# A change to a kernel

A Trainium2 kernel in Tile. Each change is traced through the code before it is run; then its result is given, and at the end why.

## The inputs

From the reference program:

~~~python
D_MODEL = 1024
BATCH = 1
SEQ = 1024
DEPTH = 2
N_A_LAYERS = DEPTH // 2
N_B_LAYERS = DEPTH - N_A_LAYERS
GDN_HEADS = 8
GDN_DK = 128
GDN_DV = 128
GDN_KDIM = GDN_HEADS * GDN_DK
GDN_VDIM = GDN_HEADS * GDN_DV
QKV_DIM = 2 * GDN_KDIM + GDN_VDIM
GDN_PROJ_DIM = QKV_DIM + GDN_VDIM + 2 * GDN_HEADS
CONV_WIDTH = 4
CHUNK = 64
SB_HEADS = 8
SB_DH = D_MODEL // SB_HEADS
SB_DIM = SB_HEADS * SB_DH
Q_BLOCK = 128
D_FF = -(-8 * D_MODEL // (3 * 256)) * 256
EPS = 1e-6
kernel_name = "yoco_gated_deltanet_stick_breaking"
_drawn_inputs = setup_inputs
def setup_inputs(seed: int = 0) -> dict:
    key = jax.random.key(seed)
    ks = jax.random.split(key, 17)
    f32 = jnp.float32
    def dense(k, shape, fan_in, scale=1.0):
        return jax.random.normal(k, shape, f32) * (scale * fan_in ** -0.5)
    def gain(k, shape):
        return 1.0 + 0.02 * jax.random.normal(k, shape, f32)
    out_scale = (2 * DEPTH) ** -0.5
    x = jax.random.normal(ks[0], (BATCH, SEQ, D_MODEL), f32)
    attn_norm = gain(ks[1], (DEPTH, D_MODEL))
    ffn_norm = gain(ks[2], (DEPTH, D_MODEL))
    gdn_w_in = dense(ks[3], (N_A_LAYERS, D_MODEL, GDN_PROJ_DIM), D_MODEL)
    gdn_conv_w = jax.random.normal(ks[4], (N_A_LAYERS, CONV_WIDTH, QKV_DIM), f32) * CONV_WIDTH ** -0.5
    gdn_a_log = jnp.log(jax.random.uniform(ks[5], (N_A_LAYERS, GDN_HEADS), f32, 1.0, 16.0))
    dt = jnp.exp(jax.random.uniform(ks[6], (N_A_LAYERS, GDN_HEADS), f32,
                                    math.log(1e-3), math.log(1e-1)))
    gdn_dt_bias = dt + jnp.log(-jnp.expm1(-dt))
    gdn_o_gain = gain(ks[7], (N_A_LAYERS, GDN_DV))
    gdn_w_out = dense(ks[8], (N_A_LAYERS, GDN_VDIM, D_MODEL), GDN_VDIM, out_scale)
    kv_norm = gain(ks[9], (D_MODEL,))
    w_kv = dense(ks[10], (D_MODEL, 2 * SB_DIM), D_MODEL)
    k_gain = gain(ks[11], (SB_DH,))
    sb_w_q = dense(ks[12], (N_B_LAYERS, D_MODEL, SB_DIM), D_MODEL)
    sb_q_gain = gain(ks[13], (N_B_LAYERS, SB_DH))
    sb_w_out = dense(ks[14], (N_B_LAYERS, SB_DIM, D_MODEL), SB_DIM, out_scale)
    ffn_w_gu = dense(ks[15], (DEPTH, D_MODEL, 2 * D_FF), D_MODEL)
    ffn_w_down = dense(ks[16], (DEPTH, D_FF, D_MODEL), D_FF, out_scale)
    return {"x": x, "attn_norm": attn_norm, "ffn_norm": ffn_norm,
            "gdn_w_in": gdn_w_in, "gdn_conv_w": gdn_conv_w, "gdn_a_log": gdn_a_log,
            "gdn_dt_bias": gdn_dt_bias, "gdn_o_gain": gdn_o_gain, "gdn_w_out": gdn_w_out,
            "kv_norm": kv_norm, "w_kv": w_kv, "k_gain": k_gain,
            "sb_w_q": sb_w_q, "sb_q_gain": sb_q_gain, "sb_w_out": sb_w_out,
            "ffn_w_gu": ffn_w_gu, "ffn_w_down": ffn_w_down}
def setup_inputs(seed=0):
    import zlib
    import numpy as np
    out = dict(_drawn_inputs(seed))
    spreads = {}
    factors = {'attn_norm': 5.203,
     'ffn_norm': 4.965,
     'gdn_o_gain': 8.0,
     'kv_norm': 23.269,
     'k_gain': 22.451,
     'sb_q_gain': 22.782}
    for name, (base, spread) in spreads.items():
        noise = np.random.default_rng([zlib.crc32(name.encode()), seed]).standard_normal(out[name].shape)
        drawn = base * np.exp(spread * noise) if base else spread * noise
        out[name] = __import__('jax').numpy.asarray(drawn.astype(out[name].dtype))
    for name, factor in factors.items():
        out[name] = (out[name] * factor).astype(out[name].dtype)
    return out
~~~

## The kernel

This version passes the check below. Parts that the changes do not touch are left out, as marked.

~~~python
# ... lines 1 to 4 stand in the diff
from concourse.masks import make_identity
from concourse._compat import with_exitstack
F32 = mybir.dt.float32
F32R = mybir.dt.float32r
U8 = mybir.dt.uint8
AF = mybir.ActivationFunctionType
ALU = mybir.AluOpType
AX = mybir.AxisListType
PSUM = bass.MemoryType.PSUM
DRAM = bass.MemoryType.DRAM
P = 128
# ... lines 16 to 38 left out
):
    nc = tc.nc
    act, dve, pool, pe, sp = nc.scalar, nc.vector, nc.gpsimd, nc.tensor, nc.sync
    x2, out2 = x[0], out[0]
    S, D = x2.shape
    NT = S // P
    KT = D // P
    H = gdn_a_log.shape[1]
    CW = gdn_conv_w.shape[1]
    NU = gdn_conv_w.shape[2] // P
    FF = ffn_w_down.shape[1]
    NF = FF // P
    HB = S // 2
    NTH = NT // 2
    DK = P
    def pool_(name, bufs=1, space=None):
# ... lines 55 to 57 left out
    main = pool_("main")
    pu = pool_("pu", 3, PSUM)
    pi = pool_("pi", 5, PSUM)
    dpool = pool_("dpool", 1, DRAM)
    def u_tile():
        return pu.tile([P, HB], F32, tag="u", name="ups")
    def i_tile(shape=(P, 4, P)):
        return pi.tile(list(shape), F32, tag="i", name="ips")
    def n_tile(shape=(P, S)):
        return main.tile(list(shape), F32, tag="n", name="n", bufs=4)
    def x_tile(dt=F32R):
        return main.tile([P, HB], dt, tag="x", name="x", bufs=4 * KT)
# ... lines 70 to 79 left out
    def split(raw, tag, bufs, shape=None, where=None):
        shape = list(raw.shape) if shape is None else shape
        where = main if where is None else where
        hi = where.tile(shape, F32R, tag=tag, name=tag + "h", bufs=bufs)
        lo = where.tile(shape, F32R, tag=tag, name=tag + "l", bufs=bufs)
        act.copy(hi, raw)
        dve.tensor_tensor(lo, raw, hi, op=ALU.subtract)
        return hi, lo
    def raw_tile(shape):
        return main.tile(shape, F32, tag="raw", name="raw", bufs=3)
    def col_raw(w2, c0):
        raw = raw_tile([P, KT, P])
        sp.dma_start(raw, w2[:, c0 : c0 + P].rearrange("(kt p) c -> p kt c", p=P))
        return raw
    def col_unit(w2, c0, gain=None):
        raw = col_raw(w2, c0)
# ... lines 96 to 101 left out
        raw = raw_tile([P, D])
        sp.dma_start(raw, w2[r * P : (r + 1) * P, :])
        return split(raw, tag, bufs, where=where)
# ... lines 105 to 110 left out
        for kt in range(KT):
# ... lines 112 to 125 left out
        def __init__(self, units, load, ahead=2):
# ... lines 127 to 135 left out
    def run(gen):
        for _ in gen:
            pass
# ... lines 139 to 157 left out
    class Norm:
        def __init__(self, gain, odd_act=True):
            self.gain, self.odd_act, self.xT, self.hn, self.todo = gain, odd_act, [], [], []
        def tile(self, ht):
            n = n_tile()
            ss = main.tile([P, 1], F32, tag="nss", name="nss", bufs=4)
            act.activation(n, ht, AF.Square, scale=float(D) ** -0.5, accum_out=ss)
            (pool if self.odd_act else dve).tensor_scalar(ss, ss, EPS, None, op0=ALU.add)
            power = pool.tensor_tensor(ss, ss, mhalf[:, 0:1], op=ALU.pow)
            if self.odd_act and len(self.hn) % 2:
                act.activation(n, ht, AF.Copy, scale=ss)
            else:
                self.behind = (power, dve.tensor_scalar(n, ht, ss, None, op0=ALU.mult))
            self.hn.append(n)
        def half(self, n=KT):
            if not self.todo:
                self.xT.append([])
                self.todo, self.hn = [(self.hn, kt) for kt in range(KT)], []
            for hn, kt in self.todo[:n]:
                ps = i_tile()
                for j in range(NTH):
                    pe.transpose(ps[:, j, :], hn[j][:, kt * P : (kt + 1) * P], ident)
                xh, xl = x_tile(), x_tile()
                psf = ps.rearrange("p a b -> p (a b)")
                if self.gain is None:
                    act.copy(xh, psf)
                    dve.tensor_tensor(xl, psf, xh, op=ALU.subtract)
                else:
                    g = self.gain[:, kt : kt + 1]
                    act.activation(xh, psf, AF.Copy, scale=g)
                    dve.scalar_tensor_tensor(xl, psf, g, xh, op0=ALU.mult, op1=ALU.subtract)
                self.xT[-1].append((xh, xl))
            self.todo = self.todo[n:]
        def row(self, t, nh, ht):
            if nh == 1:
                self.tile(ht)
            k = (MIXER_ROWS if self.gain is not None else FFN_ROWS).get(2 * t + nh, 0)
            if k:
                self.half(k)
# ... lines 197 to 212 left out
    def out_load(oT, hd, n=S):
        raw = raw_tile([P, S])
        sp.dma_start(raw[:, :n], oT[hd][:, :n])
        return raw
    def out_hid(oT, heads, raws=None, last=None):
# ... lines 218 to 220 left out
        for hf in range(2):
            for parts, raw in zip(hid, raws):
                src = raw[:, hf * HB : (hf + 1) * HB]
                if last is not None and hf == 1 and parts is hid[-1]:
                    src = last
# ... lines 226 to 230 left out
    def out_rows(w2, heads, hp=None):
# ... lines 232 to 240 left out
    def add_into(acc):
        fresh = not acc
        def put(t, nh, ps):
            if fresh:
                if nh == 0:
                    acc.append([])
                acc[t].append(x_tile(F32))
                act.copy(acc[t][nh], ps)
            else:
                dve.tensor_tensor(acc[t][nh], acc[t][nh], ps, op=ALU.add)
        return put
    def add_rows(acc, src):
        def put(t, nh, ps):
            add(t, nh, ps)
            if nh == 0:
                rows[0] = n_tile()
                sp.dma_start(rows[0][:, :D], src[t * P : (t + 1) * P, :])
            pool.tensor_tensor(acc[t][nh], acc[t][nh], rows[0][:, nh * HB : (nh + 1) * HB], op=ALU.add)
        add, rows = add_into(acc), [None]
        return put
    def final_put(acc, h, done):
        def put(t, nh, ps):
            hs = h[t][:, nh * HB : (nh + 1) * HB]
            dve.tensor_tensor(hs, hs if acc is None else acc[t][nh], ps, op=ALU.add)
            done(t, nh, h[t])
        return put
    NW = 10
# ... lines 268 to 273 left out
                self.t[t] = self.hp.tile([P, D], F32, tag="W", name="h", bufs=NW)
            return self.t[t]
    def keep_rows(norm, dst):
        def done(t, nh, ht):
            if nh == 1:
                sp.dma_start(dst[t * P : (t + 1) * P, :], ht)
            norm.row(t, nh, ht)
        return done
    def parts_of(src, hi, lo):
        act.copy(hi, src)
        dve.tensor_tensor(lo, src, hi, op=ALU.subtract)
        return hi, lo
    class PairNorm(Norm):
        def __init__(self, gain, hp):
            super().__init__(gain)
            self.hp = hp
            self.X = {n: [None] * 4 for n in ("11", "21", "T1", "T2", "T3", "T4", "22")}
            self.raw, self.nhalf = {}, 0
        def x2(self, dt=F32R):
            return self.hp.tile([P, HB], dt, tag="x2", name="x2", bufs=NX2)
        def columns(self, hn, kt):
            ps = i_tile()
            for j in range(NTH):
                pe.transpose(ps[:, j, :], hn[j][:, kt * P : (kt + 1) * P], ident)
            return ps.rearrange("p a b -> p (a b)")
        def parts(self, name, j, src, tile_=None):
# ... lines 300 to 353 stand in the diff
             4: it.c21, 3: it.c12}[p](ps)
    def triple(ps, a, b, start, stop):
        (ah, al), (bh, bl) = a, b
        pe.matmul(ps, ah, bh, start=start, stop=False, skip_group_check=True)
        pe.matmul(ps, ah, bl, start=False, stop=False, skip_group_check=True)
        pe.matmul(ps, al, bh, start=False, stop=stop, skip_group_check=True)
    def ffn(norm, rows, w_gu, w_down, hp, done, after=None, sizes=(1, 2, 2, 2, 2, 2)):
        X = norm.X
        NPAIR = NF // 2
        def W(dt=F32):
            return hp.tile([P, 2, 4, P], dt, tag="W", name="w", bufs=NW)
        def mw(dt=F32R):
            return main.tile([P, 2, 4, P], dt, tag="w", name="w", bufs=4)
        def ev():
# ... lines 368 to 374 stand in the diff
                self.i, self.w, self.sg = i, {}, None
            def load_u(self):
                self.u = col_raw(w_gu, FF + self.i * P).rearrange("p (a b) c -> p a b c", a=2)
            def load_g(self):
# ... lines 379 to 411 stand in the diff
            def c11(self, ps):
                self.sg = n_tile()
                s = self.sg[:, 0:HB]
                dve.tensor_tensor(s, self.t1, ps, op=ALU.add)
                act.activation(s, s, AF.Silu)
            def u2(self, ps):
                self.t2 = ev()
                act.copy(self.t2, ps)
            def p5(self, ps):
                pass
            def u3(self, ps, c):
                self.t3 = ev()
                act.copy(self.t3, ps)
                dve.tensor_tensor(self.t3, self.t3, c, op=ALU.add)
            def c21(self, ps):
                s = self.sg[:, 0:HB]
                dve.tensor_tensor(s, s, ps, op=ALU.mult)
                hid[self.i] = self.sg[:, :S].rearrange("p (c b x) -> p c b x", b=2, x=P)
            def c12(self, ps):
                s = self.sg[:, HB:S]
                dve.tensor_tensor(s, self.t2, ps, op=ALU.add)
                act.activation(s, s, AF.Silu)
# ... lines 434 to 451 stand in the diff
            s = W()
# ... lines 453 to 480 stand in the diff
            gs.append(list(range(q0, q0 + n)))
            q0 += n
        NB_ = 4 * len(gs)
        h = Rows(hp)
        wd = [{} for _ in gs]
        tiles, hA, hB = {}, {}, {}
# ... lines 487 to 493 stand in the diff
            def __init__(self, gi, q):
                self.gi, self.q, self.w = gi, q, {}
                wd[gi][q] = self.w
            def load(self):
                self.r = [raw_tile([P, 2, HB]) for _ in range(2)]
                for k in range(2):
                    r0 = (2 * self.q + k) * P
                    sp.dma_start(self.r[k].rearrange("p a b -> p (a b)"), w_down[r0 : r0 + P, :])
            def sums(self):
                r = self.r
                self.src = {11: r[0][:, 0], 12: r[0][:, 1], 21: r[1][:, 0], 22: r[1][:, 1]}
                if self.gi == 0:
                    return
                t, s = (W().rearrange("p a b c -> p a (b c)") for _ in range(2))
                pool.tensor_tensor(t[:, 0], r[0][:, 1], r[0][:, 0], op=ALU.subtract)
                pool.tensor_tensor(t[:, 1], r[1][:, 1], t[:, 0], op=ALU.subtract)
                pool.tensor_tensor(s[:, 0], r[1][:, 1], r[0][:, 1], op=ALU.subtract)
                pool.tensor_tensor(s[:, 1], r[1][:, 0], t[:, 1], op=ALU.subtract)
                self.src = {1: r[0][:, 0], 2: r[1][:, 0], 3: r[1][:, 1], 5: t[:, 0], 6: t[:, 1], 7: s[:, 0],
                            4: s[:, 1]}
            def split(self, *ps):
                for p in ps:
                    self.w[p] = parts_of(self.src[p], wd_tile(self.gi), wd_tile(self.gi))
        rights = {(gi, k): Right(gi, q) for gi, g in enumerate(gs) for k, q in enumerate(g)}
        def right(gi, k, what, *a):
            r = rights.get((gi, k))
            if r is not None:
                getattr(r, what)(*a)
        def hid_load(b):
            if b >= NB_:
                return
            gi, c = divmod(b, 4)
            g = gs[gi]
            if gi == 0:
                hA[b] = [mw().rearrange("p a b x -> p (a b) x")]
# ... lines 529 to 550 stand in the diff
        class Block:
            KA = {1: 0, 2: 1, 5: 2, 6: 3}
            KB = {7: 0, 4: 1, 3: 2}
            def __init__(self, b):
                self.b = b
                self.gi, self.c = divmod(b, 4)
            def plain(self, p):
                odd, nh = p // 10 - 1, p % 10 - 1
                ps = u_tile() if odd == nh else i_tile((P, HB))
                t, w = hA[self.b][0], wd[0][gs[0][0]]
# ... lines 561 to 567 stand in the diff
                    if p in self.KA:
# ... lines 569 to 583 stand in the diff
            def finish(self, odd, nh):
                if self.gi == len(gs) - 1:
                    finish(2 * self.c + odd, nh)
            def e1(self, ps):
                self.into(ps, 0, 0)
            def c11(self, ps):
# ... lines 590 to 600 stand in the diff
                self.finish(1, 0)
            def c12(self, ps):
                self.into(ps, 0, 1)
                self.finish(0, 1)
        got = {}
        def finish(t, nh):
            got[t] = got.get(t, 0) + 1
            if after is None:
                done(t, nh, h[t])
            elif got[t] == 2:
                done(t, 1, h[t])
                after.tile(h[t])
        units = [Unit(i) for i in range(NF)]
        blocks = [Block(b) for b in range(NB_)]
        items = units + blocks
        pend = []
# ... lines 617 to 791 stand in the diff
    oT0 = dpool.tile([H, P, S], F32, name="oT0")
    gcd = dpool.tile([H, S], F32, name="gcd")
    with tc.tile_pool(name="gdn", bufs=1) as gp:
        HALVES = {"et": 3, "kd": 3, "tmp": 3, "sz": 3, "tm": 1, "ot": 1}
        def half(tag):
            return gp.tile([P, 4, P], F32, tag=tag, name=tag, bufs=HALVES.get(tag, 2))
        def y_tile():
            return gp.tile([P, S], F32, tag="y", name="y", bufs=7)
        xs = [y_tile() for _ in range(NT)]
        def load_x(t):
            sp.dma_start(xs[t], x2[t * P : (t + 1) * P, :])
        load_x(0)
        NR1 = CW * NU
        vec1, vec2 = (half("gb")[:, 0, :] for _ in range(2))
        sp.dma_start(vec1[0:NR1], gdn_conv_w[0].rearrange("w (u p) -> (w u) p", p=P))
        rows2 = []
        for src in (attn_norm, ffn_norm, kv_norm, gdn_o_gain, k_gain, sb_q_gain):
            ap = src if len(src.shape) == 1 else src.rearrange("a b -> (a b)")
            rows2.append(ap.rearrange("(r p) -> r p", p=P))
        offs, r0 = [], 0
        for i, ap in enumerate(rows2):
            if i % 2 == 0:
                load_x(1 + i // 2)
            sp.dma_start(vec2[r0 : r0 + ap.shape[0]], ap)
# ... lines 816 to 829 left out
        units = [(hd, n) for hd in range(H) for n in "kvqz"]
# ... lines 831 to 841 left out
        g_ffn = [gain_cols(1, j, KT) for j in range(2)]
        g_kv = gain_cols(2, 0, KT)
        g_k = gain_cols(4, 0, 1)
        norm = Norm(g_attn[0], False)
        xT = norm.xT
        for t in range(NTH):
            norm.tile(xs[t])
# ... lines 849 to 858 left out
        k0 = split(raw0, "w", 4)
        la = Lookahead(units[1:], lambda u: col_unit(wi, (first[u[1]] + u[0]) * P), 1)
        for t in range(NTH, NT):
            norm.tile(xs[t])
# ... lines 863 to 873 left out
        BB = 16
# ... lines 875 to 920 left out
        def small(tag, bufs=4):
# ... lines 922 to 1105 left out
        pend, last_og = [], [None]
# ... lines 1107 to 1111 left out
            og = main.tile([P, 4, P], F32, tag="og", name="og")
# ... lines 1113 to 1133 left out
        act.activation(sp2, sp2, AF.Exp, scale=-1.0)
# ... lines 1135 to 1167 left out
        groups = [(0, 1), (2, 3), (4, 5), (6, 7)]
        acc = []
        def filler():
            yield from unit_steps(len(units) - 1)
            w2 = gdn_w_out[0]
            ws = out_rows(w2, groups[0][:1])
            raws = [out_load(oT0, hd) for hd in groups[0]]
            yield from unit_steps(1)
            hid = out_hid(oT0, groups[0], raws)
            ws += out_rows(w2, groups[0][1:])
            for i in range(3):
                steps = down_steps(hid, ws, add_rows(acc, x2) if i == 2 else add_into(acc))
                if i < 2:
                    out, steps = with_next(steps, out_hid, oT0, groups[i + 1])
                yield from steps
                if i < 2:
                    hid, ws = out[0], out_rows(w2, groups[i + 1])
        fill = filler()
# ... lines 1186 to 1188 left out
        for k, it in enumerate(items):
            streams = [(scan_steps(*it), SCAN), (part(fill, 2 * UNIT), 2 * UNIT)]
            if k + 1 < len(items):
                streams.append((next_steps(k + 1), PREP))
            else:
                streams.append((late(), 4 * UNIT))
# ... lines 1195 to 1218 stand in the diff
        tc.keep_in_program_order(act.preload_act_table_set("natural_log_exp_and_others"))
        def sb_tile(tag, nm):
            return ap_.tile([P, S], F32R, tag=tag, name=nm, bufs=4 if tag != "v" else 3)
        posts, clock = [], [0]
        POST, SCALE, BACK = 3000, 2000, 3000
        def post(delay, fn, *args):
            posts.append((clock[0] + delay, fn, args))
            posts.sort(key=lambda p: p[0])
        def with_posts(gen):
            for cost in gen:
                clock[0] += cost
                yield cost
                while posts and posts[0][0] <= clock[0]:
                    _, fn, args = posts.pop(0)
                    yield fn(*args)
        def flush():
            while posts:
                _, fn, args = posts.pop(0)
# ... lines 1237 to 1243 left out
            sq = main.tile([P, 4, P], F32, tag="og", name="sq")
# ... lines 1245 to 1252 left out
        def q_take(hd):
            hi, lo = sb_tile("q", "qh"), sb_tile("q", "ql")
            ss = ap_.tile([P, NT], F32, tag="ssq", name="ssq", bufs=2)
            f = f_tile(hd)
            def norm(hf):
# ... lines 1258 to 1266 left out
        def k_take(hd):
            f = f_tile(hd)
            hi, lo = sb_tile("k", "kh"), sb_tile("k", "kl")
            qkv[hd, "k"] = (hi, lo)
            def norm(hf):
# ... lines 1272 to 1276 left out
            def scale(hf, tps, ss):
# ... lines 1278 to 1394 left out
        src = {"q": (sb_w_q[0], 0, g_attn[1]), "k": (w_kv, 0, g_kv), "v": (w_kv, H, g_kv)}
        units = [(hd, n) for hd in range(H) for n in "kqv"]
# ... lines 1397 to 1399 left out
        def head_all(hd):
# ... lines 1401 to 1404 left out
            for take in takes:
                last = hd == H - 1 and take is takes[-1]
# ... lines 1407 to 1411 left out
        groups = [(0, 1), (2, 3), (4, 5), (6, 7)]
        acc = []
        def tail():
            g0, g1 = groups[:2]
            w2 = sb_w_out[0]
# ... lines 1417 to 1419 left out
            hid = out_hid(oT1, g0, raws)
            ws += out_rows(w2, g0[1:])
            yield 0
            ws1 = []
            def with_rows(steps):
                for i, cost in enumerate(steps):
                    yield cost
                    if i == 4:
                        ws1.extend(row_unit(w2, hd, tag, 4, ap_) for hd, tag in zip(g1, "kq"))
            out, steps = with_next(down_steps(hid, ws, add_into(acc)), out_hid, oT1, g1)
            yield from with_rows(steps)
            yield from down_steps(out[0], ws1, add_rows(acc, hsp))
        fill = tail()
        run(qkv_steps(0))
        flush()
        for hd in range(H):
            if hd + 1 < H:
                merge((sb_steps(hd), ATT), (qkv_steps(hd + 1), QKV))
            else:
                flush()
                merge((sb_steps(hd), ATT), (part(fill, 3 * UNIT), 3 * UNIT))
# ... lines 1441 to 1450 stand in the diff
def kernel(**inputs):
    import numpy as _np
    import concourse.bacc as _bacc
    import concourse.tile as _tile
    from concourse import mybir as _mybir
    from concourse.bass_utils import run_bass_kernel_spmd as _run
    nc = _bacc.Bacc("TRN2", target_bir_lowering=False, num_devices=1)
    arrays, args = {}, []
    for name in _INS:
        a = _np.ascontiguousarray(inputs[name])
        arrays[f"in_{name}_dram"] = a
        args.append(nc.dram_tensor(f"in_{name}_dram", a.shape, _mybir.dt.from_np(a.dtype), kind="ExternalInput").ap())
    for i, (shape, dtype) in enumerate(_OUTS):
        dt = _mybir.dt.from_np(_np.dtype(dtype))
        args.append(nc.dram_tensor(f"out_{i}_dram", shape, dt, kind="ExternalOutput").ap())
# ... lines 1466 to 1468 left out
    got = tuple(r.results[0][f"out_{i}_dram"] for i in range(len(_OUTS)))
    return got[0]
~~~

## The check

Each version is built for the chip and then run in the instruction-level simulator with its race detector on. The run must end, and the outputs must be finite and agree with the reference within bounds. A version can fail by a data race, a semaphore race, a deadlock, NaN or inf, wrong values, a read of memory that it has not written, or a refusal by the build. The simulator fills memory that was never written with NaN and refuses most reads of bytes that still belong to an earlier tile. Tile gives a tile its slot at its first write; tiles of one tag take their slots in the order in which the code first writes them, while other ready work may be reordered; a deadlock over slots is found when the kernel is built.

## Change 1, to the kernel above

~~~diff
--- before.py
+++ after.py
@@ -1,4 +1,5 @@
 from contextlib import ExitStack
+from itertools import chain
 import concourse.bass as bass
 import concourse.tile as tile
 from concourse import mybir
@@ -300,54 +301,50 @@
             tile_ = x_tile if tile_ is None else tile_
             self.X[name][j] = parts_of(src, tile_(), tile_())
         def half(self, n=KT):
-            g = lambda kt: self.gain[:, kt : kt + 1]
-            if self.nhalf == 0:
-                if not self.todo:
-                    self.todo, self.hn = [(self.hn, kt) for kt in range(KT)], []
-                for hn, kt in self.todo[:n]:
-                    r = self.x2(F32)
-                    act.activation(r, self.columns(hn, kt), AF.Copy, scale=g(kt))
-                    self.raw[kt] = r
-                    self.parts(("11", "21")[kt // 4], kt % 4, r, self.x2)
-                self.todo = self.todo[n:]
-                if not self.todo:
-                    self.nhalf = 1
-                return
-            hn, self.hn = self.hn, []
-            rr = [self.hp.tile([P, 2, HB], F32, tag="W", name="r2", bufs=NW) for _ in range(4)]
-            tt = []
-            for j in range(4):
-                r = rr[j]
-                act.activation(r[:, 0], self.columns(hn, j), AF.Copy, scale=g(j))
-                t1, t2 = x_tile(F32), x_tile(F32)
-                pool.tensor_tensor(t1, r[:, 0], self.raw[j], op=ALU.subtract)
-                act.activation(r[:, 1], self.columns(hn, 4 + j), AF.Copy, scale=g(4 + j))
-                dve.tensor_tensor(t2, r[:, 1], t1, op=ALU.subtract)
-                tt.append((t1, t2))
-            for j in range(4):
-                self.parts("T2", j, tt[j][1])
-            for j in range(4):
-                pool.tensor_tensor(rr[j][:, 0], rr[j][:, 1], rr[j][:, 0], op=ALU.subtract)
-                self.parts("T1", j, tt[j][0])
-            for j in range(4):
-                self.parts("T3", j, rr[j][:, 0])
-                pool.tensor_tensor(rr[j][:, 0], self.raw[4 + j], tt[j][1], op=ALU.subtract)
-            for j in range(4):
-                self.parts("22", j, rr[j][:, 1], self.x2)
-            for j in range(4):
-                self.parts("T4", j, rr[j][:, 0])
+            if not self.todo:
+                self.todo, self.hn = [(self.hn, kt) for kt in range(KT)], []
+            for hn, kt in self.todo[:n]:
+                r = self.x2(F32)
+                act.activation(r, self.columns(hn, kt), AF.Copy, scale=self.gain[:, kt : kt + 1])
+                self.raw[kt] = r
+                self.parts(("11", "21")[kt // 4], kt % 4, r, self.x2)
+            self.todo = self.todo[n:]
+        def second_ready(self):
+            return len(self.raw) == KT and len(self.hn) == NTH
+        def second(self, j):
+            rr = [x_tile(F32), x_tile(F32)]
+            t1 = x_tile(F32)
+            t2 = x_tile(F32) if j < 3 else main.tile([P, HB], F32, tag="og", name="t2")
+            for k, r in enumerate(rr):
+                kt = 4 * k + j
+                act.activation(r, self.columns(self.hn, kt), AF.Copy, scale=self.gain[:, kt : kt + 1])
+            dve.tensor_tensor(t1, rr[0], self.raw[j], op=ALU.subtract)
+            dve.tensor_tensor(t2, rr[1], t1, op=ALU.subtract)
+            self.parts("T2", j, t2)
+            self.tt = getattr(self, "tt", []) + [(*rr, t1, t2)]
+        def side5(self, j):
+            self.parts("T1", j, self.tt[j][2])
+        def side347(self, j):
+            r12, r22, _, t2 = self.tt[j]
+            dve.tensor_tensor(r12, r22, r12, op=ALU.subtract)
+            self.parts("T3", j, r12)
+            dve.tensor_tensor(t2, self.raw[4 + j], t2, op=ALU.subtract)
+            self.parts("22", j, r22, self.x2)
+        def side4(self, j):
+            self.parts("T4", j, self.tt[j][3])
     class Seven:
-        ORDER = (1, -3, -4, 6, 2, 5, 7)
         def __init__(self, items):
             self.items, self.bank = items, {}
-        def step(self, i, p, out=True):
+        def step(self, *a):
+            run(self.steps(*a))
+        def steps(self, i, p, out=True):
             it = self.items(i)
             key, start = {1: ("B", True), 6: ("B", False), 7: ("B", False), 4: ("B", False),
                           2: ("A", True), 5: ("C", True), 3: ("C", False)}[p]
             if start:
                 self.bank[i, key] = i_tile((P, HB)) if key == "B" else u_tile()
             ps = self.bank[i, key]
-            it.products(p, ps, start, p in (2, 3, 4))
+            yield from it.products(p, ps, start, p in (2, 3, 4))
             if p == 2 and not out:
                 return
             {1: it.e1, 2: it.c11, 6: it.u2, 5: it.p5, 7: lambda q: it.u3(q, self.bank[i, "C"]),
@@ -368,7 +365,7 @@
             return hp.tile([P, HB], F32, tag="ev", name="ev", bufs=4)
         hid = {}
         hsa = [dpool.tile([4, P, 8, P], F32, name="hsa") for _ in range(NPAIR)]
-        hsb = [dpool.tile([4, P, 3, P], F32, name="hsb") for _ in range(NPAIR)]
+        hsb = [dpool.tile([4, P, 6, P], F32, name="hsb") for _ in range(NPAIR)]
         class Unit:
             XN = {1: "11", 2: "21", 3: "22", 4: "T4", 5: "T1", 6: "T2", 7: "T3"}
             def __init__(self, i):
@@ -379,33 +376,30 @@
                 self.g = col_raw(w_gu, self.i * P).rearrange("p (a b) c -> p a b c", a=2)
             def sum12(self):
                 self.s = W()
-                pool.tensor_tensor(self.s[:, 0], self.u[:, 0], self.u[:, 1], op=ALU.add)
-                pool.tensor_tensor(self.s[:, 1], self.s[:, 0], self.g[:, 0], op=ALU.subtract)
+                dve.tensor_tensor(self.s[:, 0], self.u[:, 0], self.u[:, 1], op=ALU.add)
+                dve.tensor_tensor(self.s[:, 1], self.s[:, 0], self.g[:, 0], op=ALU.subtract)
             def sum34(self):
                 self.r = W()
-                pool.tensor_tensor(self.r[:, 0], self.g[:, 0], self.u[:, 0], op=ALU.subtract)
-                pool.tensor_tensor(self.r[:, 1], self.g[:, 1], self.s[:, 1], op=ALU.subtract)
+                dve.tensor_tensor(self.r[:, 0], self.g[:, 0], self.u[:, 0], op=ALU.subtract)
+                dve.tensor_tensor(self.r[:, 1], self.g[:, 1], self.s[:, 1], op=ALU.subtract)
             def both(self, a, b, src, tile_):
                 hi, lo = parts_of(src, tile_(F32R), tile_(F32R))
                 self.w[a], self.w[b] = (hi[:, 0], lo[:, 0]), (hi[:, 1], lo[:, 1])
-            def one(self, a, src):
-                t = W(F32R)
-                self.w[a] = parts_of(src, t[:, 0], t[:, 1])
             def split12(self):
                 self.both(5, 6, self.s, W)
             def split_g(self):
                 self.both(1, 2, self.g, mw)
-            def split3(self):
-                self.one(7, self.r[:, 0])
-            def split4(self):
-                self.one(3, self.r[:, 1])
+            def split34(self):
+                self.both(7, 3, self.r, W)
             def split22(self):
-                self.one(4, self.u[:, 1])
+                t = W(F32R)
+                self.w[4] = parts_of(self.u[:, 1], t[:, 0], t[:, 1])
             def products(self, p, ps, start, stop):
                 wh, wl = self.w[p]
                 x = X[self.XN[p]]
                 for j in range(4):
                     triple(ps, (wh[:, j], wl[:, j]), x[j], start and j == 0, stop and j == 3)
+                    yield
             def e1(self, ps):
                 self.t1 = ev()
                 act.copy(self.t1, ps)
@@ -434,18 +428,21 @@
                 pool.tensor_tensor(s, s, self.t3, op=ALU.mult)
         def put(dst, k, src):
             sp.dma_start(dst[:, :, k, :].rearrange("c p x -> p c x"), src)
+        def split_put(dst, k0, k1, *srcs):
+            hi = mw()
+            for k, v in enumerate(srcs):
+                act.copy(hi[:, k], v)
+                dve.tensor_tensor(v, v, hi[:, k], op=ALU.subtract)
+            yield
+            for k, v in enumerate(srcs):
+                put(dst, k0 + k, hi[:, k].bitcast(F32))
+                put(dst, k1 + k, v)
         def sums0():
             v = [hid.pop(k) for k in range(2)]
+            yield
+            yield
             for b in range(2):
-                hi = mw()
-                for k in range(2):
-                    s = v[k][:, :, b]
-                    act.copy(hi[:, k], s)
-                    dve.tensor_tensor(s, s, hi[:, k], op=ALU.subtract)
-                yield
-                for k in range(2):
-                    put(hsa[0], 2 * b + k, hi[:, k].bitcast(F32))
-                    put(hsa[0], 4 + 2 * b + k, v[k][:, :, b])
+                yield from split_put(hsa[0], 2 * b, 4 + 2 * b, *(t[:, :, b] for t in v))
                 yield
         def sums(q):
             v = [hid.pop(2 * q + k) for k in range(2)]
@@ -453,28 +450,24 @@
             pool.tensor_tensor(s[:, 0], v[0][:, :, 1], v[1][:, :, 1], op=ALU.add)
             pool.tensor_tensor(s[:, 1], s[:, 0], v[0][:, :, 0], op=ALU.subtract)
             yield
-            r = W()
-            pool.tensor_tensor(r[:, 0], v[0][:, :, 0], v[0][:, :, 1], op=ALU.subtract)
-            pool.tensor_tensor(r[:, 1], v[1][:, :, 0], s[:, 1], op=ALU.subtract)
-            put(hsb[q], 1, v[1][:, :, 1])
+            v3, v4 = v[0][:, :, 1], main.tile([P, 4, P], F32, tag="og", name="s4")
+            pool.tensor_tensor(v3, v[0][:, :, 0], v3, op=ALU.subtract)
+            pool.tensor_tensor(v4, v[1][:, :, 0], s[:, 1], op=ALU.subtract)
             yield
             hi = mw()
             act.copy(hi, s)
             dve.tensor_tensor(s, s, hi, op=ALU.subtract)
-            put(hsb[q], 0, r[:, 0])
-            put(hsb[q], 2, r[:, 1])
             yield
-            h2 = mw()
-            for k in range(2):
-                act.copy(h2[:, k], v[k][:, :, 0])
-                dve.tensor_tensor(v[k][:, :, 0], v[k][:, :, 0], h2[:, k], op=ALU.subtract)
+            yield
             for k in range(2):
                 put(hsa[q], 2 + k, hi[:, k].bitcast(F32))
                 put(hsa[q], 6 + k, s[:, k])
+            yield from split_put(hsa[q], 0, 4, *(t[:, :, 0] for t in v))
             yield
-            for k in range(2):
-                put(hsa[q], k, h2[:, k].bitcast(F32))
-                put(hsa[q], 4 + k, v[k][:, :, 0])
+            yield
+            yield from split_put(hsb[q], 0, 3, v3, v[1][:, :, 1])
+            yield
+            yield from split_put(hsb[q], 2, 5, v4)
             yield
         gs, q0 = [], 0
         for n in sizes:
@@ -487,7 +480,7 @@
         def wd_tile(gi):
             n = tiles.get(gi, 0)
             tiles[gi] = n + 1
-            if gi == 0 or ((n >= 20) if gi % 2 == 0 else not 16 <= n < 20):
+            if gi == 0 or n >= 20 or gi % 2 and 8 <= n < 16:
                 return hp.tile([P, HB], F32R, tag="x2", name="wd", bufs=NX2)
             return x_tile()
         class Right:
@@ -529,22 +522,18 @@
                 sp.dma_start(hA[b][0].bitcast(F32), hsa[0][c])
                 return
             hA[b] = [mw().rearrange("p a b x -> p (a b) x") for _ in g]
+            hB[b] = []
             for t, q in zip(hA[b], g):
                 sp.dma_start(t.bitcast(F32), hsa[q][c])
-            raw = (raw_tile([P, 2, 4, P]) if gi == len(gs) - 1 and after is not None else n_tile((P, 2, 4, P)))
-            hB[b] = raw[:, : len(g), :3]
-            for k, q in enumerate(g):
-                sp.dma_start(hB[b][:, k], hsb[q][c])
-        def hid_split(b):
-            if b not in hB:
-                return
-            raw, out = hB[b], []
-            n = raw.shape[1]
-            for m, e in ((0, 2), (2, 1)):
-                hi, lo = parts_of(raw[:, :, m : m + e],
-                                  *(x_tile().rearrange("p (a b c) -> p a b c", a=2, b=2)[:, :n, :e] for _ in range(2)))
-                out += [(hi[:, :, k], lo[:, :, k]) for k in range(e)]
-            hB[b] = out
+                if gi == len(gs) - 1 and after is not None:
+                    parts = [x_tile().rearrange("p (a x) -> p a x", x=P)[:, :3] for _ in range(2)]
+                    for k, t in enumerate(parts):
+                        sp.dma_start(t.bitcast(F32), hsb[q][c][:, 3 * k : 3 * k + 3])
+                else:
+                    t = main.tile([P, 2, 4, P], F32R, tag="n", name="hb", bufs=4).rearrange("p a b x -> p (a b) x")
+                    sp.dma_start(t[:, :6].bitcast(F32), hsb[q][c])
+                    parts = t[:, :3], t[:, 3:6]
+                hB[b].append(parts)
         def rows_load(c):
             for t in (2 * c, 2 * c + 1):
                 sp.dma_start(h[t], rows[t * P : (t + 1) * P, :])
@@ -561,7 +550,7 @@
                 for k in range(2):
                     m = 2 * odd + k
                     triple(ps, (t[:, m], t[:, 4 + m]), w[10 * (k + 1) + nh + 1], k == 0, k == 1)
-                (self.via if p == 21 else self.into)(ps, odd, nh)
+                self.into(ps, odd, nh)
             def products(self, p, ps, start, stop):
                 g = gs[self.gi]
                 for k, q in enumerate(g):
@@ -569,15 +558,11 @@
                         t, m = hA[self.b][k], self.KA[p]
                         left = t[:, m], t[:, 4 + m]
                     else:
-                        left = tuple(v[:, k] for v in hB[self.b][self.KB[p]])
+                        left = tuple(t[:, self.KB[p]] for t in hB[self.b][k])
                     triple(ps, left, wd[self.gi][q][p], start and k == 0, stop and k == len(g) - 1)
+                    yield
             def half(self, odd, nh):
                 return h[2 * self.c + odd][:, nh * HB : (nh + 1) * HB]
-            def via(self, ps, odd, nh):
-                e = ev()
-                act.copy(e, ps)
-                d = self.half(odd, nh)
-                pool.tensor_tensor(d, d, e, op=ALU.add)
             def into(self, ps, odd, nh):
                 d = self.half(odd, nh)
                 dve.tensor_tensor(d, d, ps, op=ALU.add)
@@ -590,11 +575,11 @@
                 self.into(ps, 0, 0)
                 self.finish(0, 0)
             def u2(self, ps):
-                self.via(ps, 0, 1)
+                self.into(ps, 0, 1)
             def p5(self, ps):
                 self.into(ps, 1, 1)
             def u3(self, ps, c):
-                self.via(ps, 1, 1)
+                self.into(ps, 1, 1)
                 self.finish(1, 1)
             def c21(self, ps):
                 self.into(ps, 1, 0)
@@ -617,175 +602,162 @@
         def beside_unit(i, s):
             u = units[i]
             j = units[i + 1] if i + 1 < NF else None
-            if s == 0:
+            if s == 0 and i > 2:
+                u.split12()
+            elif s == 1:
+                u.split34()
+            elif s == 2:
                 if j:
                     j.sum12()
-                else:
-                    right(0, 0, "sums")
-                if i > 1:
-                    u.split3()
-            elif s == 1:
-                if i > 1:
-                    u.split4()
-            elif s == 2:
+            elif s == 3:
+                if i % 2 == 0:
+                    pend.append(sums(i // 2 - 1) if i > 2 else sums0())
+            elif s == 4:
+                if j:
+                    j.split_g()
+            elif s == 5:
+                if j:
+                    j.sum34()
+            elif s == 6:
                 if j:
                     j.split22()
-            elif s == 3:
-                if j:
-                    j.sum34()
-                    if i + 2 < NF:
-                        units[i + 2].load_u()
-                if i % 2 == 0 and i >= 2:
-                    pend.append(sums(i // 2 - 1) if i > 2 else sums0())
-            elif s == 5:
-                if j:
-                    j.split_g()
-            elif s == 6:
-                if j:
-                    j.split12()
                     if i + 2 < NF:
                         units[i + 2].load_g()
-            if pend and s >= 3:
+                        units[i + 2].load_u()
+            if pend:
                 next(pend[0], None)
             if i == NF - 2 and s == 6:
                 right(0, 0, "load")
             if i == NF - 1:
-                if s == 1:
-                    right(0, 0, "split", 11, 21)
+                if s == 0:
+                    right(0, 0, "sums")
+                    right(0, 0, "split", 11, 12)
                 elif s == 2:
-                    right(0, 0, "split", 12, 22)
+                    right(0, 0, "split", 21, 22)
                     right(1, 0, "load")
                 elif s == 4:
                     hid_load(0)
                     rows_load(0)
+                    right(1, 0, "sums")
                 elif s == 5:
-                    right(1, 0, "sums")
+                    right(1, 0, "split", 1, 2)
                 elif s == 6:
-                    right(1, 0, "split", 1, 6)
+                    right(1, 0, "split", 6, 5)
+        SIDES = (1, 2, 6, 5, 7, 3, 4)
         def beside_block(b, s):
             gi, c = divmod(b, 4)
             if gi == 0:
-                if b == 0 and s == 2:
+                k = 6 + 4 * (c - 1) + s if c else s
+                if k == 2:
                     pend.append(sums(NPAIR - 1))
                 if s == 0:
-                    hid_load(b + 1)
                     if c < 3:
                         rows_load(c + 1)
-                if b == 0 and s == 1:
-                    right(1, 0, "split", 2, 5)
-                elif b == 0 and s == 3:
+                    hid_load(b + 1)
+                if k == 0:
                     right(1, 0, "split", 7)
-                elif b == 0 and s == 5:
+                elif k == 1:
                     right(1, 0, "split", 3, 4)
                     right(1, 1, "load")
-                elif c == 1 and s == 1:
+                elif k == 3:
                     right(1, 1, "sums")
-                elif c == 2 and s == 0:
-                    right(1, 1, "split", 1)
-                elif c == 2 and s == 3:
-                    right(1, 1, "split", 6)
-                elif c == 3 and s == 1:
-                    right(1, 1, "split", 2)
-                elif c == 3 and s == 3:
-                    hid_split(4)
+                elif k in (5, 7, 9, 11, 13, 15, 16):
+                    right(1, 1, "split", SIDES[(5, 7, 9, 11, 13, 15, 16).index(k)])
             else:
-                if c == 0:
-                    if s == 0:
-                        right(gi, 1, "split", 5, 7)
-                    elif s == 2:
-                        right(gi, 1, "split", 3, 4)
-                    elif s == 3:
-                        right(gi + 1, 0, "load")
-                elif c == 1:
-                    if s == 0:
-                        right(gi + 1, 0, "sums")
-                    elif s == 1:
-                        right(gi + 1, 0, "split", 1, 6)
-                    elif s == 3:
-                        right(gi + 1, 0, "split", 2, 5)
-                    elif s == 5:
-                        right(gi + 1, 0, "split", 7)
-                elif c == 2:
-                    if s == 0:
-                        right(gi + 1, 0, "split", 3, 4)
-                    elif s == 1:
-                        right(gi + 1, 1, "load")
-                    elif s == 4:
-                        right(gi + 1, 1, "sums")
-                elif c == 3:
-                    if s == 0:
-                        right(gi + 1, 1, "split", 1, 6)
-                    elif s == 2:
-                        right(gi + 1, 1, "split", 2)
+                k = 7 * c + s
                 if s == 1:
                     hid_load(b + 1)
-                elif s == 5:
-                    hid_split(b + 1)
+                if k == 1:
+                    right(gi + 1, 0, "load")
+                elif k == 4:
+                    right(gi + 1, 0, "sums")
+                elif 6 <= k < 13:
+                    right(gi + 1, 0, "split", SIDES[k - 6])
+                elif k == 13:
+                    right(gi + 1, 1, "load")
+                elif k == 15:
+                    right(gi + 1, 1, "sums")
+                elif 18 <= k < 25:
+                    right(gi + 1, 1, "split", SIDES[k - 18])
             if pend:
                 next(pend[0], None)
             if after is not None and (after.todo or len(after.hn) == NTH and not after.xT):
                 after.half(1)
         run_ = Seven(lambda i: items[i])
-        units[0].load_u()
-        units[0].load_g()
-        units[0].sum12()
-        units[0].split_g()
-        units[1].load_u()
-        units[0].sum34()
-        units[0].split12()
-        units[0].split22()
-        units[0].split3()
-        units[0].split4()
+        u0, u1, u2 = units[:3]
+        for work in ([u0.load_u, u0.load_g], [u1.load_u], [], [], [u0.sum12], [u0.split12], [u0.sum34], [u0.split_g],
+                     [u1.load_g], [], [], [u1.split_g]):
+            for f in work:
+                f()
+            yield
+        while not norm.second_ready():
+            yield
         run_.step(0, 1)
         run_.step(0, 2, False)
-        units[1].load_g()
-        units[1].split22()
-        units[1].split_g()
-        run_.step(1, 1)
-        run_.step(1, 2, False)
-        norm.half()
-        for i in range(2):
-            units[i].c11(run_.bank[i, "A"])
-        units[1].sum12()
+        u1.sum12()
+        u1.split12()
+        u1.sum34()
+        u2.load_g()
+        both = chain(run_.steps(1, 1), run_.steps(1, 2, False))
+        for j in range(4):
+            norm.second(j)
+            for _ in range(2):
+                next(both, None)
+        run(both)
+        u2.split_g()
         run_.step(0, 6)
-        units[1].sum34()
-        units[2].load_u()
+        for j in range(4):
+            norm.side5(j)
+        run_.step(1, 6)
+        for u, k in ((u0, 0), (u1, 1)):
+            u.c11(run_.bank[k, "A"])
+        u0.split34()
+        run_.step(2, 1)
         run_.step(0, 5)
-        units[1].split12()
+        u1.split34()
+        for j in range(4):
+            norm.side347(j)
+        run_.step(1, 5)
+        run_.step(2, 2)
+        u0.split22()
+        u2.load_u()
         run_.step(0, 7)
-        units[1].split3()
-        run_.step(1, 6)
-        units[2].load_g()
+        u1.split22()
+        units[3].load_u()
+        run_.step(1, 7)
+        for j in range(4):
+            norm.side4(j)
+        u2.sum12()
         run_.step(0, 3)
-        units[1].split4()
-        units[2].sum12()
+        u2.split12()
+        run_.step(1, 3)
+        u2.sum34()
+        units[3].load_g()
         run_.step(0, 4)
-        units[2].split22()
-        run_.step(1, 5)
-        units[2].split_g()
-        units[2].sum34()
-        run_.step(1, 7)
-        units[2].split12()
-        units[3].load_u()
-        units[3].load_g()
+        u2.split22()
+        run_.step(1, 4)
         for i in range(2, len(items)):
-            if i < NF:
-                order_ = Seven.ORDER
-            elif i < NF + 4:
-                order_ = (11, *((-3, -4) if i == NF else ()), 21, 12, 22)
+            b = i - NF
+            if i == 2:
+                order_ = ((1, 0), (2, 6), (3, 0), (4, 5), (5, 0), (6, 7))
+            elif b < 0:
+                order_ = tuple(enumerate((1, -4, -3, 6, 2, 5, 7)))
+            elif b < 4:
+                order_ = tuple(enumerate((11, *((-4, -3) if b == 0 else ()), 21, 12, 22)))
+            elif b == 4:
+                order_ = ((0, 1), (1, 0), (2, 5), (3, 6), (4, 2), (5, 0), (6, 7))
             else:
-                order_ = Seven.ORDER if i > NF + 4 else (1, 6, 2, 5, 7)
-            for s, p in enumerate(order_):
+                order_ = tuple(enumerate((1, -3, -4, 6, 5, 2, 7)))
+            for s, p in order_:
                 if p > 10:
                     items[i].plain(p)
-                else:
+                elif p:
                     run_.step(*((i, p) if p > 0 else (i - 1, -p)))
-                if i < NF:
+                if b < 0:
                     beside_unit(i, s)
                 else:
-                    for s_ in ((0, 1), (2,), (3, 4), (5,), (6,))[s] if len(order_) == 5 else (s,):
-                        beside_block(i - NF, s_)
-            if pend and next(pend[0], 1) is not None:
+                    beside_block(b, s)
+            if pend and (b >= 0 or i % 2) and next(pend[0], 1) is not None:
                 pend.pop(0)
         for p in (3, 4):
             run_.step(len(items) - 1, p)
@@ -1195,24 +1167,25 @@
             merge(*streams)
         run(part(fill, 4500))
         gated_out()
-    def mixer_tail(groups, oT, w2, acc, hp, done, before=(), last=None):
+    def mixer_tail(groups, oT, w2, acc, hp, done, side, before=(), last=None):
         h = Rows(hp)
         for g in groups:
             final = g is groups[-1]
             hid, ws = out_hid(oT, g, None, last if final else None), out_rows(w2, g, hp)
             run(before)
             before = down_steps(hid, ws, final_put(acc, h, done) if final else add_into(acc))
-        run(before)
+        for _ in before:
+            next(side, None)
     hsp = dpool.tile([S, D], F32, name="hsp")
     hmid = dpool.tile([S, D], F32, name="hmid")
     with tc.tile_pool(name="ffn0", bufs=1) as hp:
-        norm = PairNorm(g_ffn[0], hp)
-        mixer_tail(groups[3:], oT0, gdn_w_out[0], acc, hp, keep_rows(norm, hmid), fill, last_og[0])
-        norm1 = Norm(None)
+        norm, norm1 = PairNorm(g_ffn[0], hp), Norm(None)
         def spill(t, nh, ht):
             if nh == 1:
                 sp.dma_start(hsp[t * P : (t + 1) * P, :], ht)
-        ffn(norm, hmid, ffn_w_gu[0], ffn_w_down[0], hp, spill, norm1)
+        steps = ffn(norm, hmid, ffn_w_gu[0], ffn_w_down[0], hp, spill, norm1)
+        mixer_tail(groups[3:], oT0, gdn_w_out[0], acc, hp, keep_rows(norm, hmid), steps, fill, last_og[0])
+        run(steps)
         xT = norm1.xT
     oT1 = dpool.tile([H, P, S], F32, name="oT1")
     with tc.tile_pool(name="sba", bufs=1) as ap_:
@@ -1441,10 +1414,11 @@
     hmid1 = dpool.tile([S, D], F32, name="hmid1")
     with tc.tile_pool(name="ffn1", bufs=1) as hp:
         norm = PairNorm(g_ffn[1], hp)
-        mixer_tail(groups[2:], oT1, sb_w_out[0], acc, hp, keep_rows(norm, hmid1), fill)
-        ffn(norm, hmid1, ffn_w_gu[1], ffn_w_down[1], hp,
-            lambda t, nh, ht: sp.dma_start(out2[t * P : (t + 1) * P, nh * HB : (nh + 1) * HB],
-                                           ht[:, nh * HB : (nh + 1) * HB]))
+        steps = ffn(norm, hmid1, ffn_w_gu[1], ffn_w_down[1], hp,
+                    lambda t, nh, ht: sp.dma_start(out2[t * P : (t + 1) * P, nh * HB : (nh + 1) * HB],
+                                                   ht[:, nh * HB : (nh + 1) * HB]))
+        mixer_tail(groups[2:], oT1, sb_w_out[0], acc, hp, keep_rows(norm, hmid1), steps, fill)
+        run(steps)
 _INS = ['x', 'attn_norm', 'ffn_norm', 'gdn_w_in', 'gdn_conv_w', 'gdn_a_log', 'gdn_dt_bias', 'gdn_o_gain',
         'gdn_w_out', 'kv_norm', 'w_kv', 'k_gain', 'sb_w_q', 'sb_q_gain', 'sb_w_out', 'ffn_w_gu', 'ffn_w_down']
 _OUTS = [((1, 1024, 1024), 'float32')]
~~~

### Trace

1. Hunks in order.
   - `chain` is imported.
   - `PairNorm.half` loses its second branch. `second`, `side5`, `side347` and `side4` replace it (tags x, x2, og).
   - `Seven.step` wraps a generator, `steps`.
   - `hsb` widens from 3 to 6 planes.
   - `Unit` sums move from pool to dve, and `split34` merges two splits (tag W).
   - `sums0`/`sums` use `split_put` (tag w) and `s4` (tag og).
   - `wd_tile` redistributes between x and x2.
   - `hid_load` loads ready-made hi/lo parts (tag n, or x in the last group with `after`), and `hid_split` goes.
   - `via` becomes `into`.
   - The `beside_*` tables and the startup are rewritten, and `ffn` becomes a generator driven from `mixer_tail`.

2. Does the algebra survive? `second` gives t1 = r12 − raw[j] and t2 = r22 − t1. T2 is split from t2 and T1 from t1. `side347` overwrites r12 with r22 − r12 for T3, then t2 with raw[4+j] − t2, and splits r22 for "22". T4 splits t2. These equal the removed lines, and T2 is split before t2 is overwritten.

3. Can the x tag (`bufs=4 * KT` = 32) lock at startup? Four `second` calls take 3·4 + 3 = 15 temporaries (the fourth t2 is in og) plus 8 for T2, so 23. `side5` adds 8, so 31, and frees four t1, leaving 5 free. Each `side347` takes 2 for T3, and r12 and r22 come back once T3 and "22" are split. Afterwards T1, T2, T3 and three t2 hold 27. `side4` takes 2 and returns 1 for j<3: free goes 5, 4, 3, 2, 0. It ends at exactly 32.

4. x2, with NX2 on an omitted line: "11", "21" and raw need 24. "22" needs 8, while raw[0..3] were released by t1 and each raw[4+j] is released before its "22" split. The peak remains 24. Later groups need 16 (odd) plus 8 (even), also 24. The old code held "11", "21" and raw together too, so at least 24 exist.

5. Generator ends: `while not norm.second_ready(): yield` needs 8 raw entries and 4 hn. MIXER_ROWS is omitted. The old ffn called `norm.half()` once to obtain all of T1 to T4, so the rows had already finished the first half. After the mixer both conditions hold, so `run(steps)` ends. No yield follows that loop, and nothing in `ffn` runs before its first `next`. `X = norm.X` binds the same dict.

6. raw tag, 3 slots. u0.u, u0.g and u1.u fill it. `u1.load_g` follows `u0.sum34` and `u0.split_g`, so u0.g is dead. `u2.load_g` follows `u1.sum34`, with `u1.split_g` earlier. `u2.load_u` follows `u0.split22`, and `units[3].load_u` follows `u1.split22`. `units[3].load_g` follows `u2.sum34`. In the loop, both loads come after `split22`. `right(0, 0, "load")` at i=20, s=6 follows unit 21's `split22`. Each later `Right.load` follows the previous one's last split (k=12 then 13; in the first group, side 4 at k=1).

7. w tag, 4 slots: u0 and u1 take two each, and `u2.split_g` follows both units' products 1 and 2. In steady state `j.split_g` at s=4 follows product 2 of the current unit, leaving at most one `hi` from sums. Blocks hold two for b and two for b+1.

8. W, `NW = 10`. At i+1, s=0: s, r and split22 (3), the previous unit's w73 and split22 (3), the sums tile (1), new w56 (2), so 9. s=1 adds two after `s` and the previous split22 retire. In blocks, eight h plus t and s make 10, and a second Right's sums come after the first's last split. At i=21, s=4: 5 + 2 + 2 = 9.

9. ev, 4 slots: t1 of u0 and u1, t2 of u0 and u1. Both `c11` calls retire t1 before unit 2's `e1`, and unit 2's own t1 retires at `step(2, 2)` before the two t3. PSUM u, 3 slots: A0 and A1 retire before C0, C1 and A2. i holds B0, B1 and B2 beside transposes.

10. Is a pending sums generator finished when popped? For i=4, nexts fall at s=3..6 (4), then seven at i=5 make 11, and `sums` yields exactly 11 times. The twelfth, after i=5, returns 1 and pops. `sums0`, started at i=2, s=3, finishes at i=3, s=1. The last `sums(10)` starts at b=0, s=2, after -4 and -3 completed unit 21, and ends in b=2, well before its hsb data is loaded in group 5.

11. Order -4 before -3 sets `hid[self.i]` before `c12` writes the second half. The pop is at s=3, while -3 is s=2. Bank B still accumulates 1, 6, 7, 4 and C accumulates 5, 3. In blocks, 5 precedes 7, so `finish(1, 1)` sees both additions.

12. hsb planes: v3, v[1][:, :, 1] in 0 and 1, lows in 3 and 4; v4 in 2, low in 5. `KB = {7: 0, 4: 1, 3: 2}` and the slices :3 and 3:6 match. v3 is overwritten only after `s[:, 0]` read it; v[1][:, :, 0] is split only after v4 used it. Every plane has a writer before its load.

13. x in the last group with `after`. An even group places 20 wd tiles in x, an odd one 12, together 32 by k=20. `hid_load(20)` at b=19, s=1 wants 4 more: group 4's side 1 (n=0, 1, 14, 15) is all x and finishes at b=19, s=0, freeing 4. For `after.half(1)` from b=22, s=2: 12 wd + hB[22] 4 + hB[23] 4 = 20, so six calls fill 32 by b=23, s=0. The seventh, at s=1, uses side 1 of q0, freed at s=0. The eighth, at s=2, uses hB[22], freed by -4.

14. n tag: hB takes two per block, so 4 for b and b+1. Group 5 uses x instead, so norm1's four rows fit. Row t=4 is traced at b=23, s=1 while the first four are still being transposed. Its slot waits on halves seven and eight, whose x slots come from products that do not depend on it. No cycle closes.

15. Legality: sums on dve use SBUF; `into` reads one PSUM operand on VectorE, which the Trainium skill's PSUM page permits. GpSimd keeps only SBUF operands. og holds [P, HB] fp32, the same 2 KiB; t2 retires at `side4(3)`, before `s4` at i=4.

16. Weighing: no printed line yields a wrong value or an unwritten read. The riskiest access is the x tile of the last group's hB, closed by side 1 of group 4 retiring at b=19, s=0. Residual risk is a slot deadlock between the side generator and the omitted `out_rows` tags. The forecast is a pass.

Verdict before the run: it passes the check (chance of passing: 81 in 100).

### Result

The version passed the check. It also gave the right result on a Trainium2 chip.

## Why change 1 passed

A near version deadlocked:

~~~text
DeadlockException: Deadlock detected!
Tile x_8066 (needed by I-8068, InstTensorTensor from kernel.py::285) is waiting for a slot of tag 'x' (without tag= or offset=, a tile's tag is its name) of pool 'main' (bufs=32); all of that tag's slots are held by x_7756, x_7757, x_7785, x_7786, x_7813, x_7814, x_7829, x_7844, x_7845, x_7872, x_7873, x_7876, x_7877, x_7880, x_7881, x_7884, x_7885, x_7945, x_7946, x_7955, x_7956, x_7965, x_7966, x_7975, x_7976, x_8053, x_8054, x_8057, x_8058, x_8061, x_8062, x_8065.
[cut]
~~~

From that version to this one:

~~~diff
--- before.py
+++ after.py
@@ -315,5 +315,5 @@
             rr = [x_tile(F32), x_tile(F32)]
             t1 = x_tile(F32)
-            t2 = x_tile(F32) if j else main.tile([P, HB], F32, tag="og", name="t2")
+            t2 = x_tile(F32) if j < 3 else main.tile([P, HB], F32, tag="og", name="t2")
             for k, r in enumerate(rr):
                 kt = 4 * k + j
@@ -760,5 +760,5 @@
             if pend and (b >= 0 or i % 2) and next(pend[0], 1) is not None:
                 pend.pop(0)
-        for p in (4, 3):
+        for p in (3, 4):
             run_.step(len(items) - 1, p)
     oT0 = dpool.tile([H, P, S], F32, name="oT0")
~~~

The narrowest place is the startup count of tag `x`, with `bufs=4 * KT` = 32. After `side347`, T1, T2 and T3 hold 24 slots; units from 2 on still multiply by them. Three `t2` tiles make 27. Each `side4(j)` first takes two slots for T4 and can return its `t2` only once both halves are written. With `x_tile(F32) if j < 3`, the four calls peak at 29, 30, 31 and 32. The last `t2` lies in `og`, so call 3 does not wait for an x slot of its own source.

The near version put `t2` of j = 0 in `og`. Call 0 then returned nothing. The calls peak at 29, 31 and 32, and call 3 needs 33.

The message fits. 32 x tiles are held, and `x_8066` waits for the InstTensorTensor, likely the `dve.tensor_tensor(lo, src, hi, op=ALU.subtract)` of `parts_of`. `x_7829` is likely t2 of j = 3, which that very instruction must read before the slot returns.

The rule is from the message and the code: a tile waits while all slots of its tag are held, and a slot held by the waiter's own source cannot come free. The deadlock stopped the build, so nothing reached a chip. The passing version also gave the right result on the chip.

The trace in hindsight. Step 3 decided it: "free goes 5, 4, 3, 2, 0" recounts exactly, and it is the count that the near version breaks by one tile. Step 16 nevertheless named the last group's hB as the riskiest access; step 13's count for it also holds.

Step 7 is false in "Blocks hold two for b and two for b+1": in the first group `hA[b] = [mw()...]` takes one tile per block. The tag still fits.

Step 4 rested on the unprinted NX2 and step 5 on the omitted MIXER_ROWS. The pass settles both, and the doubt about the omitted `out_rows` tags, as far as the build goes.

To carry over. When a temporary moves between a full tag and a spare one, count the tag's slots call by call: the tile to move out is the one whose slot would come back too late for the last allocation, and a source cannot return its slot before its split's results have theirs.
